# A change to a kernel

A Trainium2 kernel in raw Bass. Each change is traced through the code before it is run; then its result is given, and at the end why.

## The inputs

From the reference program:

~~~python
D_MODEL = 2048
BATCH = 1
SEQ = 256
DEPTH = 1
CHUNK = 64
MEM_LEN = 256
Q_BLOCK = 128
TOKEN_BLOCK = 128
EPS = 1e-6
ROPE_THETA = 10000.0
A_WIDTH = D_MODEL // 2
A_HEADS = 8
A_HEAD_DIM = A_WIDTH // A_HEADS
IDX_HEADS = 16
IDX_DIM = 64
TOP_K_MAX = 256
POOL_WIDTH = D_MODEL // 4
POOL_WINDOWS = (2, 4, 8, 16)
POOL_GROUP = POOL_WIDTH // 4
M_WIDTH = D_MODEL // 4
M_HEADS = 4
M_HEAD_DIM = M_WIDTH // M_HEADS
IN_SPLITS = (A_WIDTH, A_WIDTH, A_WIDTH, IDX_HEADS * IDX_DIM, IDX_DIM, IDX_HEADS, POOL_WIDTH, M_WIDTH)
IN_WIDTH = 3 * A_WIDTH + IDX_HEADS * IDX_DIM + IDX_DIM + IDX_HEADS + POOL_WIDTH + M_WIDTH
MIX_WIDTH = A_WIDTH + POOL_WIDTH + M_WIDTH
PEER_HEADS = 8
N_KEYS = 128
N_EXPERTS = N_KEYS * N_KEYS
PEER_TOPK = 16
PEER_KEY_DIM = 256
kernel_name = 'hybrid_dsa_pool_mem_peer_block'
_drawn_inputs = setup_inputs
def setup_inputs(seed: int = 0) -> dict:
    key = jax.random.key(seed)
    ks = jax.random.split(key, 20)
    f32 = jnp.float32
    def nrm(k, shape, scale):
        return jax.random.normal(k, shape, f32) * scale
    def gain(k, shape):
        return 1.0 + 0.02 * jax.random.normal(k, shape, f32)
    L = DEPTH
    return {
        'x': jax.random.normal(ks[0], (BATCH, SEQ, D_MODEL), f32),
        'mem': jax.random.normal(ks[1], (BATCH, MEM_LEN, D_MODEL), f32),
        'attn_norm_gain': gain(ks[2], (L, D_MODEL)),
        'w_in': nrm(ks[3], (L, D_MODEL, IN_WIDTH), D_MODEL ** -0.5),
        'q_norm_gain': gain(ks[4], (L, A_HEAD_DIM)),
        'k_norm_gain': gain(ks[5], (L, A_HEAD_DIM)),
        'pool_w': nrm(ks[6], (L, len(POOL_WINDOWS), POOL_GROUP, POOL_GROUP), POOL_GROUP ** -0.5),
        'pool_scale': gain(ks[7], (L, POOL_WIDTH)),
        'mem_norm_gain': gain(ks[8], (L, D_MODEL)),
        'w_mem_kv': nrm(ks[9], (L, D_MODEL, 2 * M_WIDTH), D_MODEL ** -0.5),
        'mq_norm_gain': gain(ks[10], (L, M_HEAD_DIM)),
        'mk_norm_gain': gain(ks[11], (L, M_HEAD_DIM)),
        'w_out': nrm(ks[12], (L, MIX_WIDTH, D_MODEL), MIX_WIDTH ** -0.5),
        'ffn_norm_gain': gain(ks[13], (L, D_MODEL)),
        'peer_w_q': nrm(ks[14], (L, D_MODEL, PEER_HEADS * PEER_KEY_DIM), D_MODEL ** -0.5),
        'peer_sub_keys_1': nrm(ks[15], (L, N_KEYS, PEER_KEY_DIM // 2), (PEER_KEY_DIM // 2) ** -0.5),
        'peer_sub_keys_2': nrm(ks[16], (L, N_KEYS, PEER_KEY_DIM // 2), (PEER_KEY_DIM // 2) ** -0.5),
        'peer_u': nrm(ks[17], (L, N_EXPERTS, D_MODEL), D_MODEL ** -0.5),
        'peer_v': nrm(ks[18], (L, N_EXPERTS, D_MODEL), 0.5),
    }
def setup_inputs(seed=0):
    import zlib
    import numpy as np
    out = dict(_drawn_inputs(seed))
    spreads = {}
    factors = {'q_norm_gain': 14.053,
     'k_norm_gain': 11.666,
     'mem_norm_gain': 6.411,
     'mq_norm_gain': 6.713,
     'mk_norm_gain': 7.367,
     'pool_scale': 8.0,
     'ffn_norm_gain': 5.012}
    for name, (base, spread) in spreads.items():
        noise = np.random.default_rng([zlib.crc32(name.encode()), seed]).standard_normal(out[name].shape)
        drawn = base * np.exp(spread * noise) if base else spread * noise
        out[name] = jnp.asarray(drawn.astype(out[name].dtype))
    for name, factor in factors.items():
        out[name] = (out[name] * factor).astype(out[name].dtype)
    return out
~~~

## The kernel

This version passes the check below. Parts that the changes do not touch are left out, as marked.

~~~python
from contextlib import ExitStack
import concourse.bass as bass
from concourse import mybir
import numpy as np
F32 = mybir.dt.float32
F32R = mybir.dt.float32r
U32 = mybir.dt.uint32
ALU = mybir.AluOpType
ACT = mybir.ActivationFunctionType
AX_X = mybir.AxisListType.X
P = 128
D = 2048
S = 256
TB = S // P
KT = D // P
EPS = 1e-6
A_HEADS, M_HEADS, IDX_HEADS = 8, 4, 16
UNIT = 2048
C = 512
CHUNKS = [("km", 0, 0, C), ("vm", 0, 512, C),
          ("qm", 1, 4688, C), ("qi", 1, 3072, C), ("qi", 1, 3584, C), ("ki", 1, 4096, 80), ("q", 1, 0, C),
          ("k", 1, 1024, C), ("q", 1, 512, C), ("k", 1, 1536, C), ("v", 1, 2048, C), ("v", 1, 2560, C),
          ("pu", 1, 4176, C)]
NC = len(CHUNKS)
UNITS_OF = [4 if ch[3] == C else 1 for ch in CHUNKS]
FIRST_OF = [sum(UNITS_OF[:c]) for c in range(NC + 1)]
CHUNK_OF = [c for c in range(NC) for _ in range(UNITS_OF[c])]
N_X = FIRST_OF[2]
N_KI = FIRST_OF[5]
N_OUT = FIRST_OF[-1]
N_WQ = N_OUT + 16
N_EXP = N_WQ + 16
QTR = 32
QUARTERS = P // QTR
N_ALL = N_EXP + 2 * QUARTERS * QTR
NORMED = [c for c in range(NC) if CHUNKS[c][0] in ("q", "k", "qm", "km")]
TR_CHUNKS = [c for c in range(NC) if CHUNKS[c][0] in ("qi", "ki", "q", "k", "qm", "km")]
TR_STEPS = sorted((FIRST_OF[c + 1] + 2 + part, c, part) for c in TR_CHUNKS for part in range(2)
                  if not (CHUNKS[c][0] == "ki" and part == 0))
TR_AT = {slot: t for t, (slot, _, _) in enumerate(TR_STEPS)}
TR_DONE = {(c, part): t + 1 for t, (_, c, part) in enumerate(TR_STEPS)}
IDX_AT = {26 + g: g for g in range(8)}
TOP_AT = (35, 36, 37, 38)
HEAD_SLOTS = [16 + i for i in range(M_HEADS)] + [39 + i for i in range(A_HEADS)]
HEADS = len(HEAD_SLOTS)
LOGIT_AT = {x: i for i, x in enumerate(HEAD_SLOTS)}
PROBT_AT = {x + 1: i for i, x in enumerate(HEAD_SLOTS)}
AV_AT = {x + 2: i for i, x in enumerate(HEAD_SLOTS)}
XSQ_SLOT = 2
PEER_HEADS, PEER_K = 8, 16
SLOTS = PEER_HEADS * PEER_K
GT = 8
GROUPS = S // GT
EXP_TILE = 10
SLOT_TILE = 15
ROUTE = 16
PAIR_AT = (7, 11)
ADD_ORDER = (1, 0, 2, 3, 4, 5, 6, 7)
NOT_ADMISSIBLE = -1e38
TAKEN = -3e38
ATT_SCALE = 128.0 ** -0.5
IDX_SCALE = 64.0 ** -0.5
def u_first(q):
    return N_EXP + 2 * QTR * q
def v_first(q):
    return u_first(q) + QTR
def pool_share(n):
    return 1536 if N_OUT + 2 <= n < N_EXP + ROUTE + 2 else 1024
def build(nc, a, out):
    with ExitStack() as ctx:
        def sb(name, shape, dt=F32):
            return ctx.enter_context(nc.sbuf_tensor(name, shape, dt))
        def sem(name):
            return ctx.enter_context(nc.semaphore(name))
        resid = sb("resid", [P, TB, D])
        big = sb("big", [P, 2 * QTR * S])
        XT = sb("XT", [P, KT, 2, S], F32R)
        raw = sb("raw", [P, 2, UNIT])
        hi = sb("hi", [P, 2, UNIT], F32R)
        lo = sb("lo", [P, 2, UNIT], F32R)
# ... lines 81 to 126 left out
        def mixed_of(i):
            return qmT[:, i, :] if i < M_HEADS else qT[:, i - M_HEADS, :]
# ... lines 129 to 135 left out
        i1T, i2T = scr[:, 2048:2304], scr[:, 2304:2560]
        gT = scr[:, 2560:3072].rearrange("p (n t) -> p n t", n=2)
# ... lines 138 to 148 left out
        bank = [ctx.enter_context(nc.psum_tensor(f"bank{i}", [P, 512], F32)) for i in range(8)]
# ... lines 150 to 158 left out
        pe_used = sem("pe_used")
# ... lines 160 to 188 left out
        comb_done = sem("comb_done")
# ... lines 190 to 195 left out
        slots_psum = sem("slots_psum")
        slots_evac = sem("slots_evac")
        gsplit_done = sem("gsplit_done")
# ... lines 199 to 203 left out
        prod_done = sem("prod_done")
        ah_done = sem("ah_done")
        al_done = sem("al_done")
        v_added = sem("v_added")
        out_done = sem("out_done")
        dve_step = sem("dve_step")
        block = ctx.enter_context(nc.Block())
        def xt_before(r):
            return KT * r
        @block.sync
        def _(sp):
            def load_unit(n, slot, src):
                if not (isinstance(n, int) and n < 2):
                    sp.wait_ge(hi_done, n - 1)
                    sp.wait_ge(lo_dve_done, n - 1)
                    sp.wait_ge(lo_pool_done, n - 1)
                sp.dma_start(raw[:, slot, 0:src.shape[-1]], src).then_inc(raw_in[slot], 16)
# ... lines 221 to 238 left out
                    for s in range(2):
                        load_unit(i * 2 + (n0 + s), (n0 + s) % 2,
                                  a["v"][:, bass.ds(i * 2 + (q * QTR + s), 1), :].rearrange("p o f -> p (o f)"))
            for i, x in enumerate(ADD_ORDER):
                b, c = x // 4, x % 4
                sp.wait_ge(v_added, 8 * (QUARTERS - 1) + i + 1)
                sp.dma_start(out[b * P:(b + 1) * P, c * C:(c + 1) * C], resid[:, b, c * C:(c + 1) * C])\
                    .then_inc(out_done, 16)
            sp.wait_ge(out_done, 16 * 4 * TB)
        @block.gpsimd
        def _(pool):
            def lo_pool(n, slot, share):
                pool.wait_ge(hi_done, n + 1)
                if not (isinstance(n, int) and n < 2):
                    pool.wait_ge(pe_used, n - 1)
                nc.gpsimd.tensor_tensor(lo[:, slot, 0:share], raw[:, slot, 0:share], hi[:, slot, 0:share].bitcast(F32),
                                        ALU.subtract).then_inc(lo_pool_done, 1)
            def lo_pool_range(first, end):
                with pool.Fori(0, (end - first) // 2) as i:
                    for s in range(2):
                        lo_pool(i * 2 + (first + s), (first + s) % 2, pool_share(first))
            def weigh(g_abs, t0, s):
                pool.wait_ge(oh2_eq, g_abs + 1)
                o = oh2[:, s, :, :, :]
                nc.gpsimd.tensor_tensor(o, o, gT[:, :, bass.ds(t0, GT)].rearrange("p n t -> p t n").unsqueeze(3)
                                        .to_broadcast([P, GT, 2, QTR]), ALU.mult).then_inc(oh2_done, 1)
            lo_pool(0, 0, pool_share(0))
            lo_pool(1, 1, pool_share(1))
            lo_pool_range(2, 10)
            pool.wait_ge(xt_psum, 8)
            pool.dma_start(poolM, a["c_pool"]).then_inc(poolm_in, 16)
            lo_pool_range(10, N_OUT + 1)
            lo_pool(N_OUT + 1, (N_OUT + 1) % 2, pool_share(N_OUT + 1))
            lo_pool_range(N_OUT + 2, N_EXP + ROUTE + 2)
            pool.wait_ge(gsplit_done, 1)
            for s in range(2):
                weigh(s, s * GT, s)
            with pool.Fori(0, (QTR - ROUTE) // 2 - 1) as i:
                for s in range(2):
                    n = N_EXP + ROUTE + 2 + s
                    lo_pool(i * 2 + n, n % 2, pool_share(n))
                    for r in range(2):
                        weigh(i * 4 + (2 * s + r + 2), i * (4 * GT) + (2 * s + r + 2) * GT, r)
            for s in range(2):
                n = N_EXP + QTR + s
                lo_pool(n, n % 2, pool_share(n))
                if s == 0:
                    for g in range(GROUPS - 2, GROUPS):
                        weigh(g, g * GT, g % 2)
            for q in range(QUARTERS):
                if q >= 1:
                    for s in range(2):
                        weigh(q * GROUPS + s, s * GT, s)
                    n0 = u_first(q) + 2
                    with pool.Fori(0, QTR // 2 - 1) as i:
                        for s in range(2):
                            lo_pool(i * 2 + (n0 + s), (n0 + s) % 2, pool_share(n0))
                            weigh(i * 2 + (q * GROUPS + s + 2), i * (2 * GT) + (s + 2) * GT, s)
                    for s in range(2):
                        n = n0 + QTR - 2 + s
                        lo_pool(n, n % 2, pool_share(n))
                n0 = v_first(q) + 2
                lo_pool_range(n0, n0 + QTR if q < QUARTERS - 1 else N_ALL)
        @block.scalar
        def _(act):
            def make_hi(n):
                act.wait_ge(raw_in[n % 2], 16 * (n // 2 + 1))
                if n >= 2:
                    act.wait_ge(pe_used, n - 1)
                nc.scalar.activation(hi[:, n % 2, :], raw[:, n % 2, :], ACT.Copy).then_inc(hi_done, 1)
            def make_hi_loop(i, n0):
                act.wait_ge(raw_in[n0 % 2], i * 16 + 16 * (n0 // 2 + 1))
                act.wait_ge(pe_used, i * 2 + (n0 - 1))
                nc.scalar.activation(hi[:, n0 % 2, :], raw[:, n0 % 2, :], ACT.Copy).then_inc(hi_done, 1)
            def square(src, junk, b, o):
                return nc.scalar.activation(junk, src, ACT.Square, accum_out=ssq[:, b, o:o + 1])
            def row_std(r):
                act.wait_ge(var_done, r + 1)
                nc.scalar.activation(rstd[:, r, :], var, ACT.Sqrt).then_inc(std_done, 1)
            def xt_high(psum_round, xt_round, gain):
                for k in range(KT):
                    act.wait_ge(xt_psum, 8 * psum_round + k // 2 + 1)
                    src = bank[4 + k // 2 % 4][:, (k % 2) * S:(k % 2 + 1) * S]
                    nc.scalar.activation(XT[:, k, 0, :], src, ACT.Copy, scale=gains[:, gain, k:k + 1]).then_inc(xt_hi, 1)
# ... lines 323 to 337 left out
            def head_std(c):
                act.wait_ge(hvar_done, NORMED.index(c) + 1)
                nc.scalar.activation(hstat[:, 2, :], hstat[:, 1, :], ACT.Sqrt).then_inc(hstd_done, 1)
# ... lines 341 to 351 left out
            def index_relu(g):
                act.wait_ge(idx_psum, g + 1)
                if g >= 1:
                    act.wait_ge(idx_added, g)
                for h in range(2):
                    ins = nc.scalar.activation(relu[:, h, :, :], bank[6 + h][:, :].rearrange("p (j s) -> p j s", j=2),
                                               ACT.Relu, scale=IDX_SCALE)
                ins.then_inc(idx_relu, 1)
            def exponentials(i):
                act.wait_ge(logit_masked, i + 1)
                for b in range(TB):
                    ins = nc.scalar.activation(prob[:, i % 2, b, :], prob[:, i % 2, b, :], ACT.Exp,
                                               bias=astat[:, i % 2, 0, b:b + 1], accum_out=astat[:, i % 2, 1, b:b + 1])
                ins.then_inc(prob_exp, 1)
            def evac_probT(i):
                act.wait_ge(probT_psum, i + 1)
                if i >= 2:
                    act.wait_ge(av_psum, i - 1)
                nc.scalar.activation(probT[:, i % 2, :, :], bank[7][:, :].rearrange("p (b s) -> p b s", b=TB),
                                     ACT.Copy).then_inc(probT_evac, 1)
            def evac_av(i):
                act.wait_ge(av_psum, i + 1)
                nc.scalar.activation(mixed_of(i), bank[5][:, 0:S], ACT.Copy).then_inc(av_evac, 1)
# ... lines 375 to 436 left out
            def load_gelu_table(i):
                nc.scalar.activation(table_junk[:, i:i + 1], ident[:, 0:1], ACT.Gelu)
            def gelu(i, j0, q):
                act.wait_ge(comb_done, i * 2 + (16 + q * QTR + j0 + 1))
                nc.scalar.activation(acts[:, bass.ds(i * 2 + j0, 1), :], comb[:, (u_first(q) + j0) % 2, :].unsqueeze(1), ACT.Gelu)\
                    .then_inc(gelu_done, 1)
            for q in range(QUARTERS):
                n0 = u_first(q)
                if q == 0:
                    load_gelu_table(0)
                    for first, end in ((0, EXP_TILE), (EXP_TILE, SLOT_TILE // 2 * 2)):
                        with act.Fori(0, (end - first) // 2) as i:
                            for s in range(2):
                                make_hi_loop(i, n0 + first + s + 2)
                                gelu(i, first + s, 0)
                        if end == EXP_TILE:
                            act.wait_ge(pick_shift, 1)
                            nc.scalar.activation(pick, pick, ACT.Exp).then_inc(pick_exp, 1)
                            load_gelu_table(1)
                    for j in range(SLOT_TILE // 2 * 2, ROUTE):
                        if j == SLOT_TILE:
                            for x, dst in enumerate((i1T, i2T)):
                                act.wait_ge(slots_psum, x + 1)
                                nc.scalar.activation(dst, bank[4 + x][:, 0:S], ACT.Copy).then_inc(slots_evac, 1)
                        make_hi(n0 + j + 2)
                        gelu(0, j, 0)
                    with act.Fori(0, (QTR - ROUTE) // 2) as i:
                        for s in range(2):
                            make_hi_loop(i, n0 + ROUTE + s + 2)
                            gelu(i, ROUTE + s, 0)
                else:
                    with act.Fori(0, QTR // 2) as i:
                        for s in range(2):
                            make_hi_loop(i, n0 + s + 2)
                            gelu(i, s, q)
                n0 = v_first(q)
                for s in range(2):
                    act.wait_ge(prod_done, q * QTR + s + 1)
                    nc.scalar.activation(ah[:, s, :], prod[:, s, :], ACT.Copy).then_inc(ah_done, 1)
                with act.Fori(0, QTR // 2 - 1) as i:
                    for s in range(2):
                        make_hi_loop(i, n0 + s + 2)
                        act.wait_ge(prod_done, i * 2 + (q * QTR + s + 3))
                        nc.scalar.activation(ah[:, s, :], prod[:, s, :], ACT.Copy).then_inc(ah_done, 1)
                if q < QUARTERS - 1:
                    for s in range(2):
                        make_hi(n0 + QTR + s)
        @block.vector
        def _(dve):
            steps = [0]
            def step(ins):
                steps[0] += 1
                ins.then_inc(dve_step, 1)
            def steps_but(k):
                dve.wait_ge(dve_step, steps[0] - k)
            def link(ins):
                step(ins)
                steps_but(0)
            tt = nc.vector.tensor_tensor
            def lo_dve(n, slot, share):
                dve.wait_ge(hi_done, n + 1)
                if not (isinstance(n, int) and n < 2):
                    dve.wait_ge(pe_used, n - 1)
                tt(lo[:, slot, share:UNIT], raw[:, slot, share:UNIT], hi[:, slot, share:UNIT].bitcast(F32),
                   ALU.subtract).then_inc(lo_dve_done, 1)
            def row_rstd(r):
                dve.wait_ge(ssq_done, r + 1)
                sums = ssq[:, :, 0]
                if r == 2:
                    link(nc.vector.tensor_reduce(ssum, ssq, AX_X, ALU.add))
                    sums = ssum
                nc.vector.tensor_scalar(var, sums, 1.0 / D, EPS, ALU.mult, ALU.add).then_inc(var_done, 1)
                dve.wait_ge(std_done, r + 1)
                nc.vector.reciprocal(rstd[:, r, :], rstd[:, r, :]).then_inc(rstd_done, 1)
                dve.wait_ge(rstd_done, r + 1)
            def xt_low(xt_round, gain):
                for k in range(KT):
                    dve.wait_ge(xt_hi, xt_before(xt_round) + (k | 1) + 1)
                    src = bank[4 + k // 2 % 4][:, (k % 2) * S:(k % 2 + 1) * S]
                    nc.vector.scalar_tensor_tensor(XT[:, k, 1, :], src, gains[:, gain, k:k + 1],
                                                   XT[:, k, 0, :].bitcast(F32), ALU.mult, ALU.subtract).then_inc(xt_lo, 1)
            def heads_a(c):
                z = zt[:, c % 2].rearrange("p b (h d) -> p (b h) d", d=P)
                t = tmpA.rearrange("p (h d) -> p h d", d=P)
                dve.wait_ge(z_evac, c + 1)
                link(tt(t, z, z, ALU.mult))
                link(nc.vector.tensor_reduce(hstat[:, 0, :], t, AX_X, ALU.add))
                nc.vector.tensor_scalar(hstat[:, 1, :], hstat[:, 0, :], 1.0 / P, EPS, ALU.mult, ALU.add)\
                    .then_inc(hvar_done, 1)
            def signal_ready(ins, c):
                ins.then_inc(z_ready, 1)
                dve.wait_ge(z_ready, TR_CHUNKS.index(c) + 1)
# ... lines 529 to 575 left out
            def take_eight(b):
                link(nc.vector.max(top8, score[:, b, :]))
                link(nc.vector.match_replace(score[:, b, :], top8, score[:, b, :], TAKEN))
# ... lines 579 to 658 left out
            def add_halves(b):
                nc.vector.tensor_reduce(comb[:, b, :], bank[b][:, :].rearrange("p (n t) -> p t n", n=2), AX_X, ALU.add)\
                    .then_inc(comb_done, 1)
            def combine_query(m):
                if m >= 2:
                    dve.wait_ge(key_psum, m - 1)
                dve.wait_ge(pe_used, N_WQ + m + 1)
                add_halves((N_WQ + m) % 2)
            def combine_tile(j, q, b):
                if not (isinstance(j, int) and q == 0 and j < 2):
                    dve.wait_ge(gelu_done, j + (q * QTR - 1))
                dve.wait_ge(pe_used, j + (u_first(q) + 1))
                add_halves(b)
            def key_list(m, b):
                return keysc[:, m % 2, b, :], v16[:, b, m, :], ix16[:, b, m, :]
            def pair_list(b, h):
                step(tt(cand[:, b, :].rearrange("p (a c) -> p a c", a=16),
                        v16[:, b, 2 * h, :].unsqueeze(2).to_broadcast([P, 16, 16]),
                        v16[:, b, 2 * h + 1, :].unsqueeze(1).to_broadcast([P, 16, 16]), ALU.add))
                return cand[:, b, :], pick[:, b, h, :], ci[:, b, 16 * h:16 * h + 16]
# ... lines 679 to 696 left out
            def positions():
                nc.vector.tensor_copy(ixf, ix16)
                pairs = ci.rearrange("p b (h k) -> p (b h) k", h=8)
                halves = cab.rearrange("p b (h w) k -> p (b h) w k", w=2)
                nc.vector.tensor_single_scalar(halves[:, :, 0, :], pairs, 4, ALU.logical_shift_right)
                link(nc.vector.tensor_single_scalar(halves[:, :, 1, :], pairs, 15, ALU.bitwise_and))
                link(nc.vector.tensor_copy(abf, cab))
            def entries(b, first, end):
                for a in range(first, end):
                    ins = nc.vector.scalar_tensor_tensor(
                        sel[:, a, :, :], abf[:, b, :, :], float(a),
                        ixf[:, b, :, a].unsqueeze(2).to_broadcast([P, 16, 16]), ALU.is_equal, ALU.mult)
                link(ins)
            def picked(b, which):
                nc.vector.tensor_reduce(isel[:, which, b, :].rearrange("p (h k) -> p h k", h=8),
                                        sel.rearrange("p a (h w) k -> p w h k a", w=2)[:, which], AX_X, ALU.add).then_inc(slots_picked, 1)
                dve.wait_ge(slots_picked, 2 * b + which + 1)
            def take_weights(g_abs, t0, s):
                dve.wait_ge(g_psum, g_abs + 1)
                nc.vector.tensor_reduce(gts[:, bass.ds(t0 * QTR, GT * QTR)].rearrange("p (t j) -> p t j", j=QTR),
                                        bank[2 + s][:, :].rearrange("p (t n j) -> p t j n", t=GT, n=2), AX_X, ALU.add)\
                    .then_inc(g_evac, 1)
            def one_hots(t0, s, q):
                tt(oh2[:, s, :, :, :], iota[:, q * QTR:(q + 1) * QTR].unsqueeze(1).unsqueeze(1).to_broadcast([P, GT, 2, QTR]),
                   i2T[:, bass.ds(t0, GT)].unsqueeze(2).unsqueeze(3).to_broadcast([P, GT, 2, QTR]),
                   ALU.is_equal).then_inc(oh2_eq, 1)
                tt(oh1[:, s, :, :], iota.unsqueeze(1).to_broadcast([P, GT, P]),
                   i1T[:, bass.ds(t0, GT)].unsqueeze(2).to_broadcast([P, GT, P]), ALU.is_equal).then_inc(oh1_done, 1)
            for j in range(ROUTE):
# ... lines 726 to 753 left out
                    link(tt(pick, pick, gsum.unsqueeze(3).to_broadcast([P, TB, 8, 16]), ALU.mult))
                if j == 13:
                    picked(1, 1)
                if j == SLOT_TILE:
                    dve.wait_ge(slots_psum, 3)
                    link(nc.vector.tensor_copy(gT[:, 0, :].bitcast(F32R), bank[6][:, 0:S]))
                    tt(gT[:, 1, :], bank[6][:, 0:S], gT[:, 0, :], ALU.subtract).then_inc(gsplit_done, 1)
                    dve.wait_ge(slots_evac, 2)
                    for s in range(2):
                        one_hots(s * GT, s, 0)
            with dve.Fori(0, (QTR - ROUTE) // 2 - 1) as i:
                for s in range(2):
                    n = N_EXP + ROUTE + s
                    combine_tile(i * 2 + (ROUTE + s), 0, n % 2)
                    lo_dve(i * 2 + (n + 2), n % 2, pool_share(n + 2))
                    for r in range(2):
                        take_weights(i * 4 + (2 * s + r), i * (4 * GT) + (2 * s + r) * GT, r)
                        one_hots(i * (4 * GT) + (2 * s + r + 2) * GT, r, 0)
            for s in range(2):
                n = N_EXP + QTR - 2 + s
                combine_tile(QTR - 2 + s, 0, n % 2)
                lo_dve(n + 2, n % 2, pool_share(n + 2))
                for r in range(2):
                    g = GROUPS - 4 + 2 * s + r
                    take_weights(g, g * GT, r)
                    if s == 0:
                        one_hots((g + 2) * GT, r, 0)
            for q in range(QUARTERS):
                if q >= 1:
                    for s in range(2):
                        one_hots(s * GT, s, q)
                    n0 = u_first(q)
                    with dve.Fori(0, QTR // 2 - 1) as i:
                        for s in range(2):
                            combine_tile(i * 2 + s, q, (n0 + s) % 2)
                            lo_dve(i * 2 + (n0 + s + 2), (n0 + s) % 2, pool_share(n0))
                            take_weights(i * 2 + (q * GROUPS + s), i * (2 * GT) + s * GT, s)
                            one_hots(i * (2 * GT) + (s + 2) * GT, s, q)
                    for s in range(2):
                        n = n0 + QTR - 2 + s
                        combine_tile(QTR - 2 + s, q, n % 2)
                        lo_dve(n + 2, n % 2, pool_share(n0))
                        g = GROUPS - 2 + s
                        take_weights(q * GROUPS + g, g * GT, s)
                def weighted(j, s):
                    if not isinstance(j, int):
                        j = bass.ds(j, 1)
                        x, g = acts[:, j, :].rearrange("p o t -> p (o t)"), gts_tj[:, :, j].rearrange("p t o -> p (t o)")
                    else:
                        x, g = acts[:, j, :], gts_tj[:, :, j]
                    tt(prod[:, s, :], x, g, ALU.mult).then_inc(prod_done, 1)
                def weighted_low(count, s):
                    dve.wait_ge(ah_done, count)
                    tt(al[:, s, :], prod[:, s, :], ah[:, s, :].bitcast(F32), ALU.subtract).then_inc(al_done, 1)
                dve.wait_ge(g_evac, (q + 1) * GROUPS)
                dve.wait_ge(gelu_done, q * QTR + 2)
                for s in range(2):
                    weighted(s, s)
                for s in range(2):
                    weighted_low(q * QTR + s + 1, s)
                dve.wait_ge(gelu_done, (q + 1) * QTR)
                n0 = v_first(q)
                with dve.Fori(0, QTR // 2 - 1) as i:
                    for s in range(2):
                        dve.wait_ge(al_done, i * 2 + (q * QTR + s + 1))
# ... lines 819 to 822 left out
                    for s in range(2):
                        n = n0 + QTR + s
                        lo_dve(n, n % 2, pool_share(n))
                dve.wait_ge(pe_used, n0 + QTR)
                for x in ADD_ORDER:
                    r = resid[:, x // 4, (x % 4) * C:(x % 4 + 1) * C]
                    tt(r, r, bank[x][:, :], ALU.add).then_inc(v_added, 1)
        @block.tensor
        def _(pe):
            def unit_there(n):
                pe.wait_ge(hi_done, n + 1)
                pe.wait_ge(lo_dve_done, n + 1)
                pe.wait_ge(lo_pool_done, n + 1)
# ... lines 836 to 902 left out
            def transpose_probs(i):
                pe.wait_ge(prob_ready, i + 1)
                if i >= 1:
                    pe.wait_ge(probT_evac, i)
                for k in range(TB):
                    for b in range(TB):
                        ins = nc.tensor.transpose(bank[7][:, k * S + b * P:k * S + (b + 1) * P],
                                                  prob[:, i % 2, b, k * P:(k + 1) * P], ident)
                ins.then_inc(probT_psum, 1)
            def times_v(i):
                pe.wait_ge(probT_evac, i + 1)
                if i >= 1:
                    pe.wait_ge(av_evac, i)
                h = i - M_HEADS
                pe.wait_ge(z_evac, 2 if i < M_HEADS else 11 if h < 4 else 12)
                for k in range(TB):
                    vv = vm_sb[:, k, i * P:(i + 1) * P] if h < 0 else v_sb[:, k, h * P:(h + 1) * P]
                    ins = nc.tensor.matmul(bank[5][:, 0:S], vv, probT[:, i % 2, k, :], start=(k == 0), stop=(k == TB - 1))
                ins.then_inc(av_psum, 1)
# ... lines 922 to 998 left out
            def tile(j, q, n0):
                unit_there(j + u_first(q))
                pe.wait_ge(comb_done, j + (16 + q * QTR - 1))
                expert_products(n0 % 2, n0 % 2)
            def group(g_abs, s):
                pe.wait_ge(oh1_done, g_abs + 1)
                pe.wait_ge(oh2_done, g_abs + 1)
                if not (isinstance(g_abs, int) and g_abs < 2):
                    pe.wait_ge(g_evac, g_abs - 1)
                for t in range(GT):
                    ins = nc.tensor.matmul(bank[2 + s][:, 2 * t * QTR:2 * (t + 1) * QTR], oh1[:, s, t, :],
                                           oh2[:, s, t, :, :].rearrange("p n j -> p (n j)"), start=True, stop=True)
                ins.then_inc(g_psum, 1)
            def v_products(n, slot, s, first, last):
                unit_there(n)
                for b in range(TB):
                    xh, xl = ah[:, s, b * P:(b + 1) * P], al[:, s, b * P:(b + 1) * P]
                    for c in range(4):
                        vh, vl = hi[:, slot, c * C:(c + 1) * C], lo[:, slot, c * C:(c + 1) * C]
                        o = bank[4 * b + c][:, :]
                        nc.tensor.matmul(o, xh, vh, start=first, stop=False, skip_group_check=True)
                        nc.tensor.matmul(o, xh, vl, start=False, stop=False, skip_group_check=True)
                        ins = nc.tensor.matmul(o, xl, vh, start=False, stop=last, skip_group_check=True)
                ins.then_inc(pe_used, 1)
            for q in range(QUARTERS):
                n0 = u_first(q)
                if q == 0:
                    with pe.Fori(0, SLOT_TILE // 2) as i:
                        for s in range(2):
                            tile(i * 2 + s, 0, n0 + s)
                    for j in range(SLOT_TILE // 2 * 2, SLOT_TILE):
                        tile(j, 0, n0 + j)
                    pe.wait_ge(slots_picked, 4)
                    pe.wait_ge(key_evac, 16)
                    for x in range(3):
                        for b in range(TB):
                            src = isel[:, x, b, :] if x < 2 else pick[:, b, :, :].rearrange("p h k -> p (h k)")
                            ins = nc.tensor.transpose(bank[4 + x][:, b * P:(b + 1) * P], src, ident)
                        ins.then_inc(slots_psum, 1)
                    for j in range(SLOT_TILE, ROUTE + 1):
                        tile(j, 0, n0 + j)
                    for r in range(2):
                        group(r, r)
                    tile(ROUTE + 1, 0, n0 + ROUTE + 1)
                    for r in range(2):
                        group(2 + r, r)
                    with pe.Fori(1, (QTR - ROUTE) // 2) as i:
                        for s in range(2):
                            tile(i * 2 + (ROUTE + s), 0, n0 + ROUTE + s)
                            for r in range(2):
                                group(i * 4 + (2 * s + r), r)
                else:
                    for s in range(2):
                        pe.wait_ge(v_added, 8 * (q - 1) + s + 1)
                        tile(s, q, n0 + s)
                        pe.wait_ge(v_added, 8 * (q - 1) + s + 3)
                        group(q * GROUPS + s, s)
                    with pe.Fori(1, QTR // 2) as i:
                        for s in range(2):
                            tile(i * 2 + s, q, n0 + s)
                            group(i * 2 + (q * GROUPS + s), s)
                    pe.wait_ge(v_added, 8 * q)
                pe.wait_ge(comb_done, 16 + (q + 1) * QTR)
                pe.wait_ge(g_evac, (q + 1) * GROUPS)
                n0 = v_first(q)
                for s in range(2):
                    pe.wait_ge(al_done, q * QTR + s + 1)
                    v_products(n0 + s, (n0 + s) % 2, s, s == 0, False)
                with pe.Fori(1, QTR // 2 - 1) as i:
                    for s in range(2):
                        pe.wait_ge(al_done, i * 2 + (q * QTR + s + 1))
                        v_products(i * 2 + (n0 + s), (n0 + s) % 2, s, False, False)
                for s in range(2):
                    pe.wait_ge(al_done, (q + 1) * QTR - 1 + s)
                    n = n0 + QTR - 2 + s
                    v_products(n, n % 2, s, False, s == 1)
def constants():
    pos = np.arange(S, dtype=np.float32)
    def rope(half):
        inv = (np.float32(10000.0) ** (-np.arange(half, dtype=np.float32) / np.float32(half))).astype(np.float32)
        ang = (pos[:, None] * inv[None, :]).astype(np.float32)
        t = np.stack([np.cos(ang), np.sin(ang)]).astype(np.float32)
        return np.ascontiguousarray(t.reshape(2, TB, P, half).transpose(2, 0, 1, 3))
    main = np.zeros((P, 256), np.float32)
    main[:, 0:128] = np.eye(P)
    main[:, 128:256] = np.arange(P)[None, :]
    chunk = np.arange(S) // 64
    adm = np.where(chunk[None, :] <= chunk[:, None], 0.0, NOT_ADMISSIBLE).astype(np.float32)
    adm = np.ascontiguousarray(adm.reshape(TB, P, S).transpose(1, 0, 2))
    pool = np.zeros((4, S, S), np.float32)
    for g, w in enumerate((2, 4, 8, 16)):
        for t in range(S):
            lo_ = max(t + 1 - w, 0)
            pool[g, lo_:t + 1, t] = np.float32(1.0) / np.float32(t + 1 - lo_)
            pool[g, t, t] -= 1.0
    pool = np.ascontiguousarray(pool.reshape(4, TB, P, S).transpose(2, 0, 1, 3))
    return main, adm, pool, rope(64).reshape(P, -1), rope(32).reshape(P, -1)
def units(w, width):
    n = w.shape[1] // width
    k = UNIT // width
    t = w.reshape(KT // k, k, P, n, width)
    return t.transpose(3, 0, 2, 1, 4).reshape(n * (KT // k), P, k * width)
def kernel(**inputs):
# ... lines 1102 to 1126 left out
    aps = {n: nc.dram_tensor(f"in_{n}", v.shape, F32, kind="ExternalInput").ap() for n, v in arrays.items()}
    out = nc.dram_tensor("out_h", (S, D), F32, kind="ExternalOutput").ap()
# ... lines 1129 to 1132 left out
~~~

## The check

Each version is built for the chip and then run in the instruction-level simulator with its race detector on. The run must end, and the outputs must be finite and agree with the reference within bounds. A version can fail by a data race, a semaphore race, a deadlock, NaN or inf, wrong values, a read of memory that it has not written, or a refusal by the build. The simulator fills memory that was never written with NaN and refuses most reads of bytes that still belong to an earlier tile.

## Change 1, to the kernel above

~~~diff
--- before.py
+++ after.py
@@ -52,10 +52,9 @@
 GT = 8
 GROUPS = S // GT
 EXP_TILE = 10
-SLOT_TILE = 15
-ROUTE = 16
+ROUTE = 15
 PAIR_AT = (7, 11)
-ADD_ORDER = (1, 0, 2, 3, 4, 5, 6, 7)
+V_BANKS = (1, 2, 3, 0, 5, 6, 7, 4)
 NOT_ADMISSIBLE = -1e38
 TAKEN = -3e38
 ATT_SCALE = 128.0 ** -0.5
@@ -65,7 +64,7 @@
 def v_first(q):
     return u_first(q) + QTR
 def pool_share(n):
-    return 1536 if N_OUT + 2 <= n < N_EXP + ROUTE + 2 else 1024
+    return 1536 if N_OUT + 2 <= n < N_EXP + QTR + 2 else 1024
 def build(nc, a, out):
     with ExitStack() as ctx:
         def sb(name, shape, dt=F32):
@@ -204,6 +203,7 @@
         prod_done = sem("prod_done")
         ah_done = sem("ah_done")
         al_done = sem("al_done")
+        v_psum = sem("v_psum")
         v_added = sem("v_added")
         out_done = sem("out_done")
         dve_step = sem("dve_step")
@@ -239,7 +239,7 @@
                     for s in range(2):
                         load_unit(i * 2 + (n0 + s), (n0 + s) % 2,
                                   a["v"][:, bass.ds(i * 2 + (q * QTR + s), 1), :].rearrange("p o f -> p (o f)"))
-            for i, x in enumerate(ADD_ORDER):
+            for i, x in enumerate(V_BANKS):
                 b, c = x // 4, x % 4
                 sp.wait_ge(v_added, 8 * (QUARTERS - 1) + i + 1)
                 sp.dma_start(out[b * P:(b + 1) * P, c * C:(c + 1) * C], resid[:, b, c * C:(c + 1) * C])\
@@ -273,30 +273,36 @@
             pool.wait_ge(gsplit_done, 1)
             for s in range(2):
                 weigh(s, s * GT, s)
-            with pool.Fori(0, (QTR - ROUTE) // 2 - 1) as i:
+            with pool.Fori(0, (QTR - 1 - ROUTE) // 2 - 1) as i:
                 for s in range(2):
                     n = N_EXP + ROUTE + 2 + s
                     lo_pool(i * 2 + n, n % 2, pool_share(n))
                     for r in range(2):
                         weigh(i * 4 + (2 * s + r + 2), i * (4 * GT) + (2 * s + r + 2) * GT, r)
-            for s in range(2):
-                n = N_EXP + QTR + s
+            for s in range(3):
+                n = N_EXP + QTR - 1 + s
                 lo_pool(n, n % 2, pool_share(n))
                 if s == 0:
                     for g in range(GROUPS - 2, GROUPS):
                         weigh(g, g * GT, g % 2)
             for q in range(QUARTERS):
                 if q >= 1:
-                    for s in range(2):
-                        weigh(q * GROUPS + s, s * GT, s)
                     n0 = u_first(q) + 2
-                    with pool.Fori(0, QTR // 2 - 1) as i:
+                    for j in range(2):
+                        lo_pool(n0 + j, (n0 + j) % 2, pool_share(n0))
+                        for g in ((2,), (3, 4))[j]:
+                            weigh(q * GROUPS + g, g * GT, g % 2)
+                    with pool.Fori(1, QTR // 2 - 2) as i:
                         for s in range(2):
                             lo_pool(i * 2 + (n0 + s), (n0 + s) % 2, pool_share(n0))
-                            weigh(i * 2 + (q * GROUPS + s + 2), i * (2 * GT) + (s + 2) * GT, s)
+                            weigh(i * 2 + (q * GROUPS + s + 3), i * (2 * GT) + (s + 3) * GT, (s + 3) % 2)
+                    for j in range(QTR - 4, QTR):
+                        lo_pool(n0 + j, (n0 + j) % 2, pool_share(n0))
+                        if j == QTR - 4:
+                            weigh((q + 1) * GROUPS - 1, S - GT, 1)
+                if q < QUARTERS - 1:
                     for s in range(2):
-                        n = n0 + QTR - 2 + s
-                        lo_pool(n, n % 2, pool_share(n))
+                        weigh((q + 1) * GROUPS + s, s * GT, s)
                 n0 = v_first(q) + 2
                 lo_pool_range(n0, n0 + QTR if q < QUARTERS - 1 else N_ALL)
         @block.scalar
@@ -444,7 +450,7 @@
                 n0 = u_first(q)
                 if q == 0:
                     load_gelu_table(0)
-                    for first, end in ((0, EXP_TILE), (EXP_TILE, SLOT_TILE // 2 * 2)):
+                    for first, end in ((0, EXP_TILE), (EXP_TILE, ROUTE - 1)):
                         with act.Fori(0, (end - first) // 2) as i:
                             for s in range(2):
                                 make_hi_loop(i, n0 + first + s + 2)
@@ -453,26 +459,28 @@
                             act.wait_ge(pick_shift, 1)
                             nc.scalar.activation(pick, pick, ACT.Exp).then_inc(pick_exp, 1)
                             load_gelu_table(1)
-                    for j in range(SLOT_TILE // 2 * 2, ROUTE):
-                        if j == SLOT_TILE:
-                            for x, dst in enumerate((i1T, i2T)):
-                                act.wait_ge(slots_psum, x + 1)
-                                nc.scalar.activation(dst, bank[4 + x][:, 0:S], ACT.Copy).then_inc(slots_evac, 1)
-                        make_hi(n0 + j + 2)
-                        gelu(0, j, 0)
-                    with act.Fori(0, (QTR - ROUTE) // 2) as i:
+                    make_hi(n0 + ROUTE + 1)
+                    gelu(0, ROUTE - 1, 0)
+                    for x, dst in enumerate((i1T, i2T)):
+                        act.wait_ge(slots_psum, x + 1)
+                        nc.scalar.activation(dst, bank[4 + x][:, 0:S], ACT.Copy).then_inc(slots_evac, 1)
+                    with act.Fori(0, (QTR - 1 - ROUTE) // 2) as i:
                         for s in range(2):
                             make_hi_loop(i, n0 + ROUTE + s + 2)
                             gelu(i, ROUTE + s, 0)
                 else:
-                    with act.Fori(0, QTR // 2) as i:
+                    with act.Fori(0, QTR // 2 - 1) as i:
                         for s in range(2):
                             make_hi_loop(i, n0 + s + 2)
                             gelu(i, s, q)
-                n0 = v_first(q)
+                    make_hi(n0 + QTR)
+                    gelu(0, QTR - 2, q)
                 for s in range(2):
                     act.wait_ge(prod_done, q * QTR + s + 1)
                     nc.scalar.activation(ah[:, s, :], prod[:, s, :], ACT.Copy).then_inc(ah_done, 1)
+                make_hi(n0 + QTR + 1)
+                gelu(0, QTR - 1, q)
+                n0 = v_first(q)
                 with act.Fori(0, QTR // 2 - 1) as i:
                     for s in range(2):
                         make_hi_loop(i, n0 + s + 2)
@@ -754,14 +762,13 @@
                     link(tt(pick, pick, gsum.unsqueeze(3).to_broadcast([P, TB, 8, 16]), ALU.mult))
                 if j == 13:
                     picked(1, 1)
-                if j == SLOT_TILE:
-                    dve.wait_ge(slots_psum, 3)
-                    link(nc.vector.tensor_copy(gT[:, 0, :].bitcast(F32R), bank[6][:, 0:S]))
-                    tt(gT[:, 1, :], bank[6][:, 0:S], gT[:, 0, :], ALU.subtract).then_inc(gsplit_done, 1)
-                    dve.wait_ge(slots_evac, 2)
-                    for s in range(2):
-                        one_hots(s * GT, s, 0)
-            with dve.Fori(0, (QTR - ROUTE) // 2 - 1) as i:
+            dve.wait_ge(slots_psum, 3)
+            link(nc.vector.tensor_copy(gT[:, 0, :].bitcast(F32R), bank[6][:, 0:S]))
+            tt(gT[:, 1, :], bank[6][:, 0:S], gT[:, 0, :], ALU.subtract).then_inc(gsplit_done, 1)
+            dve.wait_ge(slots_evac, 2)
+            for s in range(2):
+                one_hots(s * GT, s, 0)
+            with dve.Fori(0, (QTR - 1 - ROUTE) // 2 - 1) as i:
                 for s in range(2):
                     n = N_EXP + ROUTE + s
                     combine_tile(i * 2 + (ROUTE + s), 0, n % 2)
@@ -770,8 +777,8 @@
                         take_weights(i * 4 + (2 * s + r), i * (4 * GT) + (2 * s + r) * GT, r)
                         one_hots(i * (4 * GT) + (2 * s + r + 2) * GT, r, 0)
             for s in range(2):
-                n = N_EXP + QTR - 2 + s
-                combine_tile(QTR - 2 + s, 0, n % 2)
+                n = N_EXP + QTR - 3 + s
+                combine_tile(QTR - 3 + s, 0, n % 2)
                 lo_dve(n + 2, n % 2, pool_share(n + 2))
                 for r in range(2):
                     g = GROUPS - 4 + 2 * s + r
@@ -780,21 +787,26 @@
                         one_hots((g + 2) * GT, r, 0)
             for q in range(QUARTERS):
                 if q >= 1:
-                    for s in range(2):
-                        one_hots(s * GT, s, q)
                     n0 = u_first(q)
-                    with dve.Fori(0, QTR // 2 - 1) as i:
+                    for j in range(2):
+                        combine_tile(j, q, (n0 + j) % 2)
+                        lo_dve(n0 + j + 2, (n0 + j) % 2, pool_share(n0))
+                        for g in ((0,), (1, 2))[j]:
+                            take_weights(q * GROUPS + g, g * GT, g % 2)
+                            one_hots((g + 2) * GT, g % 2, q)
+                    with dve.Fori(1, QTR // 2 - 2) as i:
                         for s in range(2):
                             combine_tile(i * 2 + s, q, (n0 + s) % 2)
                             lo_dve(i * 2 + (n0 + s + 2), (n0 + s) % 2, pool_share(n0))
-                            take_weights(i * 2 + (q * GROUPS + s), i * (2 * GT) + s * GT, s)
-                            one_hots(i * (2 * GT) + (s + 2) * GT, s, q)
-                    for s in range(2):
-                        n = n0 + QTR - 2 + s
-                        combine_tile(QTR - 2 + s, q, n % 2)
-                        lo_dve(n + 2, n % 2, pool_share(n0))
-                        g = GROUPS - 2 + s
-                        take_weights(q * GROUPS + g, g * GT, s)
+                            take_weights(i * 2 + (q * GROUPS + s + 1), i * (2 * GT) + (s + 1) * GT, (s + 1) % 2)
+                            one_hots(i * (2 * GT) + (s + 3) * GT, (s + 1) % 2, q)
+                    for j in range(QTR - 4, QTR - 1):
+                        combine_tile(j, q, (n0 + j) % 2)
+                        lo_dve(n0 + j + 2, (n0 + j) % 2, pool_share(n0))
+                        g = j + 1
+                        take_weights(q * GROUPS + g, g * GT, g % 2)
+                        if j == QTR - 4:
+                            one_hots((g + 2) * GT, g % 2, q)
                 def weighted(j, s):
                     if not isinstance(j, int):
                         j = bass.ds(j, 1)
@@ -811,8 +823,13 @@
                     weighted(s, s)
                 for s in range(2):
                     weighted_low(q * QTR + s + 1, s)
+                n0 = v_first(q)
+                combine_tile(QTR - 1, q, (n0 - 1) % 2)
+                lo_dve(n0 + 1, (n0 + 1) % 2, pool_share(n0 + 1))
+                if q < QUARTERS - 1:
+                    for s in range(2):
+                        one_hots(s * GT, s, q + 1)
                 dve.wait_ge(gelu_done, (q + 1) * QTR)
-                n0 = v_first(q)
                 with dve.Fori(0, QTR // 2 - 1) as i:
                     for s in range(2):
                         dve.wait_ge(al_done, i * 2 + (q * QTR + s + 1))
@@ -823,8 +840,11 @@
                     for s in range(2):
                         n = n0 + QTR + s
                         lo_dve(n, n % 2, pool_share(n))
-                dve.wait_ge(pe_used, n0 + QTR)
-                for x in ADD_ORDER:
+                for i, x in enumerate(V_BANKS):
+                    if i < 7:
+                        dve.wait_ge(v_psum, 7 * q + i + 1)
+                    else:
+                        dve.wait_ge(pe_used, n0 + QTR)
                     r = resid[:, x // 4, (x % 4) * C:(x % 4 + 1) * C]
                     tt(r, r, bank[x][:, :], ALU.add).then_inc(v_added, 1)
         @block.tensor
@@ -1009,25 +1029,28 @@
                     ins = nc.tensor.matmul(bank[2 + s][:, 2 * t * QTR:2 * (t + 1) * QTR], oh1[:, s, t, :],
                                            oh2[:, s, t, :, :].rearrange("p n j -> p (n j)"), start=True, stop=True)
                 ins.then_inc(g_psum, 1)
-            def v_products(n, slot, s, first, last):
+            def v_products(n, slot, s, first=False, last=False, unit_of_q=None):
                 unit_there(n)
-                for b in range(TB):
+                for x in V_BANKS:
+                    b, c = x // 4, x % 4
+                    if unit_of_q is not None and x == 0:
+                        pe.wait_ge(comb_done, 16 + (unit_of_q + 1) * QTR)
                     xh, xl = ah[:, s, b * P:(b + 1) * P], al[:, s, b * P:(b + 1) * P]
-                    for c in range(4):
-                        vh, vl = hi[:, slot, c * C:(c + 1) * C], lo[:, slot, c * C:(c + 1) * C]
-                        o = bank[4 * b + c][:, :]
-                        nc.tensor.matmul(o, xh, vh, start=first, stop=False, skip_group_check=True)
-                        nc.tensor.matmul(o, xh, vl, start=False, stop=False, skip_group_check=True)
-                        ins = nc.tensor.matmul(o, xl, vh, start=False, stop=last, skip_group_check=True)
+                    vh, vl = hi[:, slot, c * C:(c + 1) * C], lo[:, slot, c * C:(c + 1) * C]
+                    o = bank[x][:, :]
+                    nc.tensor.matmul(o, xh, vh, start=first, stop=False, skip_group_check=True)
+                    nc.tensor.matmul(o, xh, vl, start=False, stop=False, skip_group_check=True)
+                    ins = nc.tensor.matmul(o, xl, vh, start=False, stop=last, skip_group_check=True)
+                    if last and x != V_BANKS[-1]:
+                        ins.then_inc(v_psum, 1)
                 ins.then_inc(pe_used, 1)
             for q in range(QUARTERS):
                 n0 = u_first(q)
                 if q == 0:
-                    with pe.Fori(0, SLOT_TILE // 2) as i:
+                    with pe.Fori(0, ROUTE // 2) as i:
                         for s in range(2):
                             tile(i * 2 + s, 0, n0 + s)
-                    for j in range(SLOT_TILE // 2 * 2, SLOT_TILE):
-                        tile(j, 0, n0 + j)
+                    tile(ROUTE - 1, 0, n0 + ROUTE - 1)
                     pe.wait_ge(slots_picked, 4)
                     pe.wait_ge(key_evac, 16)
                     for x in range(3):
@@ -1035,43 +1058,45 @@
                             src = isel[:, x, b, :] if x < 2 else pick[:, b, :, :].rearrange("p h k -> p (h k)")
                             ins = nc.tensor.transpose(bank[4 + x][:, b * P:(b + 1) * P], src, ident)
                         ins.then_inc(slots_psum, 1)
-                    for j in range(SLOT_TILE, ROUTE + 1):
-                        tile(j, 0, n0 + j)
-                    for r in range(2):
-                        group(r, r)
-                    tile(ROUTE + 1, 0, n0 + ROUTE + 1)
-                    for r in range(2):
-                        group(2 + r, r)
-                    with pe.Fori(1, (QTR - ROUTE) // 2) as i:
+                    for s in range(2):
+                        tile(ROUTE + s, 0, n0 + ROUTE + s)
+                        for r in range(2):
+                            group(2 * s + r, r)
+                    with pe.Fori(1, (QTR - 1 - ROUTE) // 2) as i:
                         for s in range(2):
                             tile(i * 2 + (ROUTE + s), 0, n0 + ROUTE + s)
                             for r in range(2):
                                 group(i * 4 + (2 * s + r), r)
                 else:
-                    for s in range(2):
-                        pe.wait_ge(v_added, 8 * (q - 1) + s + 1)
-                        tile(s, q, n0 + s)
-                        pe.wait_ge(v_added, 8 * (q - 1) + s + 3)
-                        group(q * GROUPS + s, s)
-                    with pe.Fori(1, QTR // 2) as i:
+                    pe.wait_ge(v_added, 8 * (q - 1) + 1)
+                    tile(0, q, n0)
+                    pe.wait_ge(v_added, 8 * (q - 1) + 2)
+                    group(q * GROUPS, 0)
+                    pe.wait_ge(v_added, 8 * (q - 1) + 4)
+                    tile(1, q, n0 + 1)
+                    for g in (1, 2):
+                        group(q * GROUPS + g, g % 2)
+                    with pe.Fori(1, QTR // 2 - 1) as i:
                         for s in range(2):
                             tile(i * 2 + s, q, n0 + s)
-                            group(i * 2 + (q * GROUPS + s), s)
+                            group(i * 2 + (q * GROUPS + s + 1), (s + 1) % 2)
+                    tile(QTR - 2, q, n0 + QTR - 2)
+                    group((q + 1) * GROUPS - 1, 1)
                     pe.wait_ge(v_added, 8 * q)
-                pe.wait_ge(comb_done, 16 + (q + 1) * QTR)
+                tile(QTR - 1, q, n0 + QTR - 1)
                 pe.wait_ge(g_evac, (q + 1) * GROUPS)
                 n0 = v_first(q)
                 for s in range(2):
                     pe.wait_ge(al_done, q * QTR + s + 1)
-                    v_products(n0 + s, (n0 + s) % 2, s, s == 0, False)
+                    v_products(n0 + s, (n0 + s) % 2, s, first=s == 0, unit_of_q=q if s == 0 else None)
                 with pe.Fori(1, QTR // 2 - 1) as i:
                     for s in range(2):
                         pe.wait_ge(al_done, i * 2 + (q * QTR + s + 1))
-                        v_products(i * 2 + (n0 + s), (n0 + s) % 2, s, False, False)
+                        v_products(i * 2 + (n0 + s), (n0 + s) % 2, s)
                 for s in range(2):
                     pe.wait_ge(al_done, (q + 1) * QTR - 1 + s)
                     n = n0 + QTR - 2 + s
-                    v_products(n, n % 2, s, False, s == 1)
+                    v_products(n, n % 2, s, last=s == 1)
 def constants():
     pos = np.arange(S, dtype=np.float32)
     def rope(half):
~~~

### Trace

**Step 1. The diff, hunk by hunk.**
- Constants: `SLOT_TILE` goes, `ROUTE` falls from 16 to 15, and `V_BANKS` replaces `ADD_ORDER`.
- `pool_share`: the 1536 split now lasts to `N_EXP + QTR + 2`.
- New semaphore `v_psum`.
- Sync: the output order follows `V_BANKS`.
- Pool: the first-quarter loop is recut, three units follow it, later quarters are recut, and the next quarter's first `weigh` pair moves before the v units (`lo`, `oh2`, `lo_pool_done`, `oh2_done`).
- Scalar: recut around `ROUTE`; the last `make_hi`/`gelu` of a quarter follows the two `ah` copies.
- Vector: the gate split leaves the j loop; the last `combine_tile`, one `lo_dve` and the next `one_hots` follow `weighted_low`; the final adds wait on `v_psum`.
- Tensor: `v_products` walks `V_BANKS`, with a late `comb_done` wait before bank 0; tiles and groups are reordered.

**Step 2. Numbers.** `CHUNKS` has 13 entries, twelve of width C and one of width 80, so N_OUT = 12*4 + 1 = 49, N_WQ = 65, N_EXP = 81. `u_first` is 81, 145, 209, 273; `v_first` is 113, 177, 241, 305; N_ALL = 81 + 256 = 337. Both firsts are odd, so tile j uses bank and slot (81 + j) % 2; tile 30 is bank 1 and tile 31 is bank 0.

**Step 3. `pool_share`: do both engines split each unit alike?** Units 51 to 114 now get 1536 on either side. Pool's `lo_pool_range` uses the share of its first unit: from 51, 1536; from 115, 1024. DVE's `lo_dve(n0 + 1, ...)` in quarter 0 is unit 114 with `pool_share(114)` = 1536, and Pool's three-unit loop ends with 114 at 1536. The visible splits agree.

**Step 4. Does Pool visit every unit?** The calls, in order:
- `lo_pool(0)`, `lo_pool(1)`, `lo_pool_range(2, 10)`: units 0 to 9.
- `lo_pool_range(10, N_OUT + 1)`: 10 to 50, 40 units, 10 to 49.
- `lo_pool(N_OUT + 1, ...)`: 50.
- `lo_pool_range(N_OUT + 2, N_EXP + ROUTE + 2)`, a line the diff leaves alone.

With the old ROUTE the last call was (51, 99): 48 units, 24 trips, 51 to 98. With ROUTE = 15 it is (51, 98): 47 units. Its body is `pool.Fori(0, (end - first) // 2)`, and 47 // 2 = 23 trips of two give units 51 to 96. The next Pool loop starts at `n = N_EXP + ROUTE + 2 + s` = 98. Is 97 handled elsewhere? That loop runs (32 - 1 - 15)//2 - 1 = 7 trips, 98 to 111; then `N_EXP + QTR - 1 + s` gives 112, 113, 114; then `n0 = v_first(0) + 2` = 115. No call covers unit 97.

**Step 5. The later Pool ranges.** Quarter 0 v: (115, 147), 32 units, 115 to 146. Quarter 1 u: 147, 148, then 13 trips (i = 1 to 13) for 149 to 174, then 175 to 178. Its v range starts at 179. Quarters 2 and 3 repeat this. The last range is (307, 337), 30 units, 307 to 336. None is odd and none repeats a unit, so the lost increment is never made up. The total of `lo_pool_done` is 336, for units 0 to 336 without 97.

**Step 6. What happens at tile 16 (unit 97)?** After unit 96 `lo_pool_done` is 97. PE tile 15 (unit 96) needs 97 and passes, so `pe_used` reaches 97. Tile 16 calls `unit_there(97)`: `pe.wait_ge(lo_pool_done, n + 1)` = 98. Does it stop here? Pool performs weigh 0 and 1, then `lo_pool(98)`, which needs `hi_done` 99 and `pe_used` 97. The load of 98 needs three counts of 97, all available; `make_hi_loop` for 98 needs `pe_used` 97. So unit 98 is done and its increment makes 98. Tile 16 proceeds, with `lo[:, 1, 0:1536]` still holding unit 95's residual. Those bytes were written and are ordered, so this is a wrong number rather than a NaN.

**Step 7. Does the shifted count then race or block at once?** From here PE on unit n waits for Pool's unit n + 1. `lo_pool(n + 1)` needs `pe_used` n, meaning unit n - 1 finished, and writes the other slot. The load of n, needing count n - 1, now waits for Pool's unit n - 1, which is stricter. `make_hi` for n + 1 also needs only `pe_used` n. So the shift serialises but does not block by itself.

The interleaved `weigh` calls: weigh 2 and 3 stand between `lo_pool(98)` and `lo_pool(99)`; they need `one_hots` 2 and 3, which need groups 0 and 1, issued on PE before tile 16. Tile 17 needs unit 99, reached after that. In the middle, quarter 1: tile 3 (unit 148) needs Pool unit 149, after weigh 35 and 36; `one_hots` 36 needs group 34, issued right after tile 1. Near the end, tile 30 (unit 175) needs unit 176, after weigh 63; that needs `take_weights(61)`, whose group follows tile 28. No cycle appears.

**Step 8. The quarter boundary under the shift.** Tile 31 (unit 112) needs Pool unit 113; its hi needs `pe_used` 112, from tile 30. `v_products(113)` needs Pool unit 114, whose hi comes after both `ah` copies and needs `pe_used` 113, from tile 31. `prod` needs `gelu_done` 2 and `g_evac` 32, both reached. Quarter 0 passes through; the next boundary, unit 145 needing 146, needs `pe_used` 145 from unit 144, also reached.

**Step 9. The end.** The last `v_products` is n = 305 + 30 + 1 = 336. `unit_there(336)` waits `lo_pool_done` 337. Pool's last operation is unit 336, bringing it to 336, and its stream ends. PE stays there for ever; `v_psum` and the last `pe_used` never come, so DVE waits on `v_psum` 7*3 + 1 and SP on `v_added` 25. This is a hang on every schedule.

**Step 10. The remaining places.**
- Does the first v write to bank 1 meet DVE's read of tile 30? `al_done` 1 is incremented by a DVE op after `combine_tile(30)`; the Trainium skill's TensorE and PSUM pages describe VectorE's queue as strict FIFO, so the read precedes.
- Bank 0 has `comb_done` 16 + 32(q+1); banks 2 and 3 have `g_evac`.
- Quarter 1's re-entry: tile 0 writes bank 1 after one add, group 32 bank 2 after two, and tile 1 with group 33 (banks 0 and 3) after four. `V_BANKS` adds 1, 2, 3, 0, so these match.
- `comb` reuse by tile 31 waits `gelu_done` 30, which covers gelu 29, the slot's last reader.
- `v_psum` gets seven increments per quarter, and `7 * q + i + 1` matches.
- `expert_products` is partly left out and is not judged.

**Step 11. Weighing.** The odd range drops Pool's residual for unit 97. Its first effect is a stale operand in tile 16, ordered and finite, but no output can be compared because the final unit's wait needs one more increment than exists. No printed line shows a race before that. The forecast is a hang at `unit_there(336)`.

Verdict before the run: it deadlocks (chance of passing: 3 in 100).

### Result

The version deadlocked.

~~~text
DeadlockException: Deadlock detected!
simulate(): machine quiescent with 48 timeline(s) still parked — deadlock:
  core 0 I-4849: parked on SemWait { wait: SyncWait { sync_type: semaphore, id: 161, ant_name: Some("v_psum"), wait_mode: sem_ge_imm, wait_value: Some(22), wait_reg: None }, receive_overhead_ns: 7 }
  core 0 I-639: parked on SemWait { wait: SyncWait { sync_type: semaphore, id: 162, ant_name: Some("v_added"), wait_mode: sem_ge_imm, wait_value: Some(25), wait_reg: None }, receive_overhead_ns: 0 }
  core 0 I-9934: parked on SemWait { wait: SyncWait { sync_type: semaphore, id: 112, ant_name: Some("lo_pool_done"), wait_mode: sem_ge_imm, wait_value: Some(337), wait_reg: None }, receive_overhead_ns: 29 }
[cut]
~~~

## Trying a fix

Step 4 found it: with `ROUTE = 15` the Pool range (51, 98) holds 47 units and drops 97. Hence `lo_pool_done` ends at 336 against the awaited 337, leaving `v_psum` 22 and `v_added` 25 unmet. Pool must visit unit 97 before `gsplit_done`.

~~~diff
--- before.py
+++ after.py
@@ -270,5 +270,6 @@
             lo_pool_range(10, N_OUT + 1)
             lo_pool(N_OUT + 1, (N_OUT + 1) % 2, pool_share(N_OUT + 1))
-            lo_pool_range(N_OUT + 2, N_EXP + ROUTE + 2)
+            lo_pool_range(N_OUT + 2, N_EXP + ROUTE + 1)
+            lo_pool(N_EXP + ROUTE + 1, (N_EXP + ROUTE + 1) % 2, pool_share(N_EXP + ROUTE + 1))
             pool.wait_ge(gsplit_done, 1)
             for s in range(2):
~~~

The range (51, 97) has 46 units in 23 trips, and the single call does unit 97 in slot 1 with share 1536. It needs `hi_done` 98 and `pe_used` 96, both available before the gate split. The total becomes 337. The remaining risk is in left-out lines: the share used by DVE's v loop, and aliases of buffers that the earlier `one_hots` write. The printed counts and orders agree, so a pass is likely. Chance of passing: 84 in 100.

The patched version passed the check.

The run confirms that the shortfall of one increment is gone: unit 97 is done and the last wait is met. It does not test the other hunks alone, nor a chip. The patch cures the fault and gives up nothing of the change. "Pool must visit unit 97 before `gsplit_done`" is too strong: the gate split needs PE only through tile 14 and the transposes that follow it, so `lo_pool(97)` could also follow that wait, ahead of `lo_pool(98)`.

## Why change 1 failed

The deciding rule is the code's own: a `wait_ge` can pass only if enough increments exist, and a range walked in pairs by `// 2` loses its last unit when its length is odd. The even length of 48 protected the passing kernel. A chip would be harmed too (not run): by the code the increment does not exist, and the Trainium skill's hang page lists unsatisfiable semaphore waits as a cause of hangs.

The trace in hindsight. Step 4 decided it, with steps 5 and 9 carrying the count to the end, and all three hold. The result settles step 7's doubt: the shifted count does not block early, since the printed waits are those of the last quarter. The stale `lo` of step 6 is never judged by a comparison of outputs; the patched version does not have it, because unit 97 is now computed. Step 10's first bullet infers completion from strict FIFO on VectorE; the passing run reports no race there, which settles nothing about the chip. Step 10 leaves `expert_products` unjudged, and the finding rests on printed lines only.

To carry over. When a constant that bounds a two-per-trip loop changes parity, recount the units of every range using it, unedited calls included, and compare the semaphore's total increments with the last wait.
